# A change to a kernel

A Trainium2 kernel in raw Bass. Each change is traced through the code before it is run; then its result is given, and at the end why.

## The inputs

From the reference program:

~~~python
D_MODEL = 1024
BATCH = 1
SEQ = 512
DEPTH = 1
CHUNK = 64
SUB_CHUNK = 16
HG_DK = 128
HG_HEADS = D_MODEL // HG_DK
HG_DV = D_MODEL // HG_HEADS
HG_FD = HG_HEADS * HG_DK
HG_DI = HG_HEADS * HG_DV
LB_TAIL_LOGIT = 2.0
GM_BLOCK = 128
GM_WIDTH = D_MODEL
GM_GROUPS = 8
GM_CG = GM_WIDTH // GM_GROUPS
D_FF = -(-8 * D_MODEL // (3 * 256)) * 256
IN_WIDTH = 2 * HG_FD + 2 * HG_DI + 2 * GM_WIDTH + 2 * D_MODEL
IN_SPLITS = (HG_FD, 2 * HG_FD, 2 * HG_FD + HG_DI, 2 * HG_FD + 2 * HG_DI,
             2 * HG_FD + 2 * HG_DI + GM_WIDTH, 2 * HG_FD + 2 * HG_DI + 2 * GM_WIDTH,
             2 * HG_FD + 2 * HG_DI + 2 * GM_WIDTH + D_MODEL)
DEEPNORM_ALPHA = (2.0 * DEPTH) ** 0.25
DEEPNORM_BETA = (8.0 * DEPTH) ** -0.25
LN_EPS = 1e-5
RMS_EPS = 1e-6
_first_inputs = first_inputs
_narrow_inputs = first_inputs
DEPTH_2 = 2
HEAD_DIM = 64
ATTN_Q_HEADS = 8
ATTN_KV_HEADS = 2
ATTN_GROUP = ATTN_Q_HEADS // ATTN_KV_HEADS
ATTN_WIDTH = ATTN_Q_HEADS * HEAD_DIM
WINDOW = 128
def setup_inputs(seed=0):
    out = dict(first_inputs(seed))
    for name, value in second_inputs(seed + 1).items():
        if name != "x":
            out[name + "_2"] = value
    return out
def setup_inputs(seed=0):
    import zlib
    import numpy as np
    out = dict(_drawn_inputs(seed))
    spreads = {}
    factors = {'norm1_g_2': 5.833,
     'attn_q_norm_g_2': 200.0,
     'attn_k_norm_g_2': 200.0,
     'attn_sinks_2': 64.0,
     'rwkv_w2_2': 64.0,
     'rwkv_a0_2': 8.0,
     'rwkv_k_k_2': 200.0,
     'rwkv_k_a_2': 8.0,
     'rwkv_lnx_g_2': 200.0,
     'rwkv_lnx_b_2': 200.0,
     'norm2_g_2': 29.341}
    for name, (base, spread) in spreads.items():
        noise = np.random.default_rng([zlib.crc32(name.encode()), seed]).standard_normal(out[name].shape)
        drawn = base * np.exp(spread * noise) if base else spread * noise
        out[name] = jnp.asarray(drawn.astype(out[name].dtype))
    for name, factor in factors.items():
        out[name] = (out[name] * factor).astype(out[name].dtype)
    return out
~~~

## The kernel

This version passes the check below. Parts that the changes do not touch are left out, as marked.

~~~python
from contextlib import ExitStack
import numpy as np
import concourse.bass as bass
from concourse import mybir
F32, F32R = mybir.dt.float32, mybir.dt.float32r
ALU, ACT, AX = mybir.AluOpType, mybir.ActivationFunctionType, mybir.AxisListType
P = 128
T = 512
D = 1024
DT = D // P
FF = 2816
FT = FF // P
LAYERS = 2
HEADS = 8
# ... lines 15 to 19 left out
PAIRS = 4
ALPHA = 2.0 ** 0.25
RWKV_DECAY = float(np.exp(np.float32(-0.5)))
KB = 256
FILLS_1 = 32 + 16 + 4 * 8 + 8 + 44 + 24
FILLS_L = 16 + 32 + 4 + 12 + 4 + 4 + 8 + 44 + 24
# ... lines 26 to 31 stand in the diff
ORDER = "FAAFAAFAAFAA"
FILL_AT = [k for k, x in enumerate(ORDER) if x == "F"]
ADA_AT = [k for k, x in enumerate(ORDER) if x == "A"]
ADA_FIRST = 16
# ... lines 36 to 44 left out
CONST, N_CONST = columns([("ident", 128), ("ones", 128), ("blk1", 128), ("chunk_start", T), ("upper", 64), ("incl", 64),
# ... lines 46 to 55 left out
COND_KB = 108.5
# ... lines 57 to 65 left out
RT_H = {"qr": 0, "kr": 2, "qx": 4, "kz": 6, "t1": 8, "t2": 10, "rs": 12, "kz_t": 14}
RT_A = {"v_t": 0, "st": 2, "state": 6}
MID, MID_FIRST = 44, 32
GATE_B, GATE_A, GATE_C = 20, 28, 36
H_TILE = 48
MID_BANK = [k % 4 for k in range(MID_FIRST)] + [k % 2 for k in range(MID - MID_FIRST)]
SKEW = [MID_BANK.count(b) - MID // 4 for b in range(4)]
def mid_entry(k):
# ... lines 74 to 77 left out
    gate, t = divmod(k - GATE_B, 8)
# ... lines 79 to 85 left out
def build(nc, dram, out, scratch):
    ctx = ExitStack()
    with ctx:
# ... lines 89 to 91 left out
        def sem(name):
            if name not in sems:
                sems[name] = ctx.enter_context(nc.semaphore(name))
            return sems[name]
        FILL = 8 * 128
# ... lines 97 to 99 left out
        H = sb("H", DT * T)
        XH = sb("XH", DT * T, F32R)
        XL = sb("XL", DT * T, F32R)
        con = sb("con", N_CONST)
        par1 = sb("par1", N_PAR1)
        par2 = sb("par2", LAYERS * N_PAR2)
        mod = sb("mod", 48)
        cond = sb("cond", 8)
        lbs = sb("lbs", 16)
        lbt = sb("lbt", 32)
        small = sb("small", 64)
        sb("to_line", 8)
        arena = sb("arena", int(ARENA_KB * KB))
        arena_at = nc.sbuf_base - int(ARENA_KB * KB) * 4
        HH = nc.alloc_sbuf_tensor_at("HH", [P, FT * T], F32R, offset=arena_at)
        HL = nc.alloc_sbuf_tensor_at("HL", [P, FT * T], F32R, offset=arena_at + 4 * FT * T)
        psum = ctx.enter_context(nc.psum_tensor("psum", [P, 8 * 512], F32))
        def A(kb, n=T, at=0):
            lo = int(kb * KB)
            if isinstance(at, int):
                return arena[:, lo + at:lo + at + n]
            return arena[:, bass.ds(lo + at, n)]
        def tile(t, n, at):
            return t[:, at:at + n] if isinstance(at, int) else t[:, bass.ds(at, n)]
        def C(name, n, at=0):
            return tile(con, n, CONST[name] + at)
        def TB(name, n, at=0):
            return A(92, n, TABLE[name] + at)
        def P1(name, at=0, n=1):
            return tile(par1, n, PAR1[name] + at)
        def P2(l, name, at=0, n=1):
            return tile(par2, n, l * N_PAR2 + PAR2[name] + at)
        def bank(b, n=512, at=0):
            return psum[:, 512 * b + at:512 * b + at + n]
# ... lines 134 to 136 left out
        def rt(name, n, at=0):
            if name in RT_A:
                return A(RT_A[name], n, at)
            lo = RT_H[name] * KB + at
            return H[:, lo:lo + n]
# ... lines 142 to 148 stand in the diff
            return ap.rearrange("p (a c) -> p a c", c=c)
        def bc(ap, n):
            return ap.unsqueeze(1).broadcast_to([ap.shape[0], n, ap.shape[1]])
# ... lines 152 to 154 left out
        hi_ready = sem("hi_ready")
        lo_ready = sem("lo_ready")
# ... lines 157 to 176 stand in the diff
            with sp.Fori(0, FILLS_HG // 2) as i:
                for s in range(2):
                    sp.wait_ge(lo_ready, 2 * i + s + 1)
                    entry(2 * i + s + 2, s)
            with sp.Fori(0, HEADS // 2) as i:
                for k in range(12):
# ... lines 183 to 189 stand in the diff
                with sp.Fori(0, (end - first) // 2) as i:
                    for s in range(2):
                        sp.wait_ge(lo_ready, first - 2 + 2 * i + s + 1)
# ... lines 193 to 212 left out
        def _(pool):
            def lo_part(f, j):
                pool.wait_ge(hi_ready, f + 1)
                for part in range(4):
                    to = j * FILL + part * FILL // 4
# ... lines 218 to 229 left out
        def _(pe):
            mm = nc.tensor.matmul
            def blocks(slot, xh, xl, out_ap, cols, tiles, first, last, ready=None, lo_tiles=None):
                n = len(cols)
                for k in range(n):
                    if ready:
                        ready(k)
                    w = slot * FILL + cols[k] * 128
                    x0, l0 = tiles[k] * T, (lo_tiles or tiles)[k] * T
                    ops = [(w_hi, xh, x0), (w_lo, xh, x0), (w_hi, xl, l0)]
                    for o, (wt, xt, x0) in enumerate(ops):
                        ins = mm(out_ap, wt[:, w:w + 128], xt[:, x0:x0 + T],
                                 start=first and k == 0 and o == 0, stop=last and k == n - 1 and o == 2)
                return ins
            def by_pairs(name, n):
                def ready(k):
                    if k % 2 == 0:
# ... lines 247 to 270 stand in the diff
                    pe.wait_ge(lo_ready, f + j + 1)
                    for h in range(2):
                        b = (2 * j + h) % 4
                        pe.wait_ge(chunk_out[b], c + skew * SKEW[b] + j // 2)
                        blocks(j, HH, HL, bank(b), range(4 * h, 4 * h + 4), range(tile0, tile0 + 4), True, True)\
                            .then_inc(fill_done if h else half_done, 1)
            def gemm2816(f, c, value, skew=0):
                with pe.Fori(0, 2) as i:
                    for j in range(12):
                        q, part = divmod(j, 3)
# ... lines 281 to 283 left out
                        if part == 0:
                            pe.wait_ge(chunk_out[q], c + skew * SKEW[q] + i)
                        n = min(8, FT - 8 * part)
                        blocks(j % 4, HH, HL, bank(q), range(n), range(8 * part, 8 * part + n), part == 0, part == 2)\
                            .then_inc(fill_done, 1)
# ... lines 289 to 308 stand in the diff
                    pe.wait_ge(chunk_out[b], c)
            def transposes(b, src, n=4):
# ... lines 311 to 328 stand in the diff
                    q, part = divmod(emitted_1[0], 8)
                    j = q % 4
                    xh, xl = (HH, HL) if q >= 24 else (XH, XL)
                    if part == 0:
                        if q == 24:
                            pe.wait_ge(sem("hg_y"), HEADS)
                        pe.wait_ge(lo_ready, 32 + q + 1)
                        pe.wait_ge(chunk_out[j], 8 + q // 4)
                    ins = blocks(j, xh, xl, bank(j), [part], [part], part == 0, part == 7)
                    if part == 7:
# ... lines 339 to 345 stand in the diff
                    condition_sum(a - 1)
                at_ = ADA_AT[a % 8]
                pe.wait_ge(w_loaded[at_ % 2], arrived(FILLS_HG + 12 * (a // 8), at_))
                for kt in range(DT):
# ... lines 350 to 352 left out
                ins.then_inc(sem("ada_done"), 1)
            def hgrn_head(h):
# ... lines 355 to 358 left out
                transposes(4, lambda k: hg("kdec", 128, 128 * k))
                transposes(5, lambda k: A(60, 128, h * T + 128 * k)).then_inc(sem("hg_tr"), 1)
# ... lines 361 to 367 stand in the diff
                            ins = mm(bank(6, SUB, 64 * cc + SUB * s)[64 * (c % 2):64 * (c % 2) + 64],
# ... lines 369 to 372 left out
                for c in range(NCH - 1):
                    p0, t0 = 64 * (c % 2), 128 * (c // 2)
# ... lines 375 to 391 left out
                mm(bank(7), C("ones", 128), hg("rstd", T), start=True, stop=True).then_inc(sem("hg_var"), 1)
# ... lines 393 to 395 left out
            condition_sum(ADA_LATER - 1).then_inc(sem("ada_done"), 1)
            pe.wait_ge(sem("gm_acc"), 1)
            mm(bank(4), C("ones", 128), A(V_SUM_KB), start=True, stop=True).then_inc(sem("ln_sum"), 1)
# ... lines 399 to 401 left out
            mm(bank(5), C("ones", 128), A(76), start=True, stop=True).then_inc(sem("ln_var"), 1)
# ... lines 403 to 417 left out
            fill_1(24)
# ... lines 419 to 429 stand in the diff
                for j in range(4):
                    pe.wait_ge(lo_ready, f0 + 12 + j + 1)
                    pe.wait_ge(chunk_out[j], c0 + 3 + l * SKEW[j])
                    for k in range(DT):
# ... lines 434 to 438 left out
                def fill(n):
                    for _ in range(n):
                        k, part = divmod(emitted[0], 8)
# ... lines 442 to 446 left out
                            pe.wait_ge(sem("rms_x"), 24 * l + 8 + part + 1)
# ... lines 448 to 490 left out
                two = [(e, p) for e in range(2) for p in range(PAIRS)]
# ... lines 492 to 538 left out
                def step(c, what):
# ... lines 540 to 693 left out
        def _(act):
# ... lines 695 to 707 left out
            def gemm(f, c, n, take=None):
                with act.Fori(0, n // 4) as i:
                    for j in range(4):
                        if take:
                            act.wait_ge(fill_done, f + 4 * i + j + 1)
                            take(i, j, chunk_out[j])
                        hi(f + 4 * i, j, f + 4 * i + LEAD + (0 if isinstance(f, int) and f < 32 else ADA_LATER))
# ... lines 715 to 721 left out
            def ln_exp_tables():
                act.preload_act_table_set("natural_log_exp_and_others")
            def rstd(name, b, scale, eps, out_ap, done):
# ... lines 725 to 733 stand in the diff
            def rms_hi(l, name, t):
                fn(XH[:, t * T:(t + 1) * T], H[:, t * T:(t + 1) * T], ACT.Identity, scale=P2(l, name, t)).then_inc(sem("rms_hi"), 1)
            def residual_rms(f, c, step, skew, l, name):
                ln_exp_tables()
                for t in range(DT):
                    for part in range(step):
                        n = step * t + part
# ... lines 741 to 756 stand in the diff
                    for j in range(4):
                        if j % 2 == 0:
                            act.wait_ge(fill_done, f + 4 * i + j + 1)
                            fn(A(88, T, j // 2 * T), bank(j), ACT.Silu).then_inc(chunk_out[j], 1)
# ... lines 761 to 776 left out
            def first_hi(f):
                act.wait_ge(w_loaded[f % 2], 16 * (f // 2) + 16)
                fn(w_hi[:, f * FILL:(f + 1) * FILL], w_raw[:, (f % 2) * FILL:(f % 2 + 1) * FILL], ACT.Copy).then_inc(hi_ready, 1)
            act.wait_ge(sem("const_in"), 48)
# ... lines 781 to 794 stand in the diff
                fn(hg("lf", T), f, ACT.Ln, scale=lbs[:, h + 8:h + 9], bias=lbs[:, h:h + 1])
                fn(hg("k", T, h % 2 * T), f, ACT.Identity, scale=lbt[:, h:h + 1], bias=lbs[:, h + 8:h + 9]).then_inc(sem("hg_lf"), 1)
# ... lines 797 to 808 left out
            act.wait_ge(sem("cond"), 2)
# ... lines 810 to 813 left out
            for j in range(4):
                act.wait_ge(fill_done, 28 + j + 1)
                take_hgrn(7, j, chunk_out[j])
                if j < FILLS_HG - 28 - LEAD:
# ... lines 818 to 824 stand in the diff
                fn(A(16 if j < 2 else 60, T, (2 * i + j % 2) * T), bank(j), ACT.Copy).then_inc(chunk_out[j], 1)
            def gelu(i):
                nc.scalar.drain()
                for kb in (60, 16):
# ... lines 829 to 846 left out
                fn(hg("rstd", T), bank(5), ACT.Square).then_inc(sem("hg_sq"), 1)
# ... lines 848 to 878 left out
                act.wait_ge(sem("ln_xc"), 4 + q + 1)
                fn(A(76, 2 * T, 2 * q * T), A(60, 2 * T, 2 * q * T), ACT.Square).then_inc(sem("ln_sq"), 1)
            take_gate_a(1)
            ln_exp_tables()
            act.wait_ge(sem("ln_var"), 2)
# ... lines 884 to 909 left out
            def sum_hi(n0):
                def take(i, j):
                    act.wait_ge(sem("mix_sum"), n0 + 4 * i + j + 1)
                    fn(XH[:, bass.ds((4 * i + j) * T, T)], A(60, T, (4 * i + j) * T), ACT.Copy).then_inc(sem("mix_hi"), 1)
                return take
            take = sum_hi(0)
            with act.Fori(0, 2) as i:
# ... lines 917 to 932 stand in the diff
                f0, c0 = l * FILLS_L + FILLS_1, l * (CHUNKS_L // 4) + CHUNKS_1 // 4
                ln_exp_tables()
# ... lines 935 to 948 left out
                    fn(XH[:, t * T:(t + 1) * T], A(U_KB, T, t * T), ACT.Copy).then_inc(sem("rms_hi"), 1)
# ... lines 950 to 1005 left out
                def step(c, what):
# ... lines 1007 to 1051 left out
                fn(at("rs", T), A(12), ACT.Square).then_inc(sem("at_sq"), 1)
# ... lines 1053 to 1083 left out
                    fn(at("rs", T), at("q", T, p * T), ACT.Square).then_inc(sem("at_sq"), 1)
# ... lines 1085 to 1137 left out
                gate = lambda kb, q: fn(A(kb, 2 * T, 2 * q * T), A(kb, 2 * T, 2 * q * T), ACT.Sigmoid).then_inc(sem("gate_s"), 1)
# ... lines 1139 to 1159 left out
        def _(dve):
            tt, ts, stt, cp = nc.vector.tensor_tensor, nc.vector.tensor_scalar, nc.vector.scalar_tensor_tensor, nc.vector.tensor_copy
            def drain():
                nc.vector.drain()
            def lo(dst, src, hi_part):
                return tt(dst, src, hi_part.bitcast(F32), ALU.subtract)
# ... lines 1166 to 1192 stand in the diff
                        k = j // 2
                        dve.wait_ge(chunk_out[j - 1], c + skew * SKEW[j - 1] + i + 1)
                        dve.wait_ge(fill_done, f + 4 * i + j + 1)
                        tt(A(105, T, k * T), bank(j), A(88, T, k * T), ALU.mult).then_inc(chunk_out[j], 1)
# ... lines 1197 to 1212 stand in the diff
                stt(XL[:, s], Ht(t, 1), P2(l, name, t), XH[:, s].bitcast(F32), ALU.mult, ALU.subtract).then_inc(sem("rms_x"), 1)
            def residual_rms(f, step, l, name, n0):
                nc.vector.memset(A(ACC_KB), 0.0)
                for t in range(DT):
# ... lines 1217 to 1224 left out
                ins.then_inc(sem("acc"), 2)
# ... lines 1226 to 1229 left out
            def ffn_rms(f, n0, n1):
                with dve.Fori(0, FT // 2) as i:
                    for j in (1, 3):
# ... lines 1233 to 1241 left out
                        at_ = bass.ds((2 * i + k) * T, T)
                        lo(HL[:, at_], A(105, T, k * T), HH[:, at_]).then_inc(sem("ffn_lo"), 1)
# ... lines 1244 to 1251 stand in the diff
            drain()
            tt(lbt[:, 8:16], P1("lb0", 0, 8), lbt[:, 0:8], ALU.subtract)
            tt(lbt[:, 16:24], P1("lb1", 0, 8), lbt[:, 0:8], ALU.subtract).then_inc(sem("lb_max"), 1)
# ... lines 1255 to 1259 left out
            tt(lbs[:, 0:8], lbt[:, 8:16], lbt[:, 24:32], ALU.mult)
            drain()
            ts(lbs[:, 8:16], lbs[:, 0:8], -1.0, 1.0, ALU.mult, ALU.add)
# ... lines 1263 to 1286 stand in the diff
            nc.vector.memset(hg("st", 512), 0.0)
            def ks_part(s):
# ... lines 1289 to 1304 left out
            def operands(h):
# ... lines 1306 to 1312 left out
                for s in range(4):
                    ins = tt(ks_part(s), ks_part(s), chunks(k)[:, :, :SUB * (s + 1)], ALU.mult)
                ins.then_inc(sem("hg_q"), 1)
# ... lines 1316 to 1322 stand in the diff
                buf = h % 2 * T
                if h < HEADS - 1:
# ... lines 1325 to 1330 left out
                for p0 in (0, 64):
                    r = slice(p0, p0 + 64)
                    ins = tt(chunks(hg("st", T), 128)[r, :, p0:p0 + 64], chunks(bank(6, 256))[r], bc(C("incl", 64)[r], 4), ALU.mult)
                ins.then_inc(sem("hg_st"), 1)
# ... lines 1335 to 1341 stand in the diff
                    ins = stt(hg("state", 128, 128 * c + 128), hg("state", 128, 128 * c), e, bank(4 if c % 2 else 7, 128, 128 * (c // 2)), ALU.mult, ALU.add)
                    if c < NCH - 2:
# ... lines 1344 to 1352 left out
                        drain()
                        tt(A(V_SUM_KB), A(V_SUM_KB), v(t), ALU.add)
# ... lines 1355 to 1360 stand in the diff
                dve.wait_ge(chunk_out[j], 1)
# ... lines 1362 to 1366 left out
            normed(HEADS - 1)
            dve.wait_ge(sem("gm_gelu"), 7)
            for t in range(6, 8):
# ... lines 1370 to 1376 stand in the diff
                stt(xc, bc(bank(4), 2), -1.0 / D, xc, ALU.mult, ALU.add).then_inc(sem("ln_xc"), 1)
            dve.wait_ge(sem("ada_done"), ADA_LATER + 1)
# ... lines 1379 to 1385 stand in the diff
                tt(A(76 + 8 * h, 2 * T), A(76 + 8 * h, 2 * T), A(80 + 8 * h, 2 * T), ALU.add)
# ... lines 1387 to 1390 left out
            dve.wait_ge(sem("ln_rstd"), 2)
# ... lines 1392 to 1414 left out
            for i in range(2):
# ... lines 1416 to 1422 left out
                for j in range(4):
# ... lines 1424 to 1440 stand in the diff
                dve.wait_ge(sem("ln_sq"), 20 + 2 * h + 2)
                tt(A(16 + 8 * h, 2 * T), A(16 + 8 * h, 2 * T), A(20 + 8 * h, 2 * T), ALU.add)
# ... lines 1443 to 1449 stand in the diff
                    dve.wait_ge(fill_done, f)
                    tt(A(12, T, q * T), bank(j), A(R_KB), ALU.mult).then_inc(chunk_out[j], 1)
                def normed(t):
                    stt(A(U_KB, T, t * T), Ht(t, 1), P2(l, "norm1", t), A(R_KB), ALU.mult, ALU.mult).then_inc(sem("rms_u"), 1)
# ... lines 1454 to 1473 left out
                    dve.wait_ge(sem("rms_hi"), 24 * l + 8 + t + 1)
                    s = slice(t * T, (t + 1) * T)
                    lo(XL[:, s], A(U_KB, T, t * T), XH[:, s]).then_inc(sem("rms_x"), 1)
# ... lines 1477 to 1555 left out
                def step(c):
# ... lines 1557 to 1683 left out
def shape_constants():
    con = np.zeros((P, N_CONST), np.float32)
# ... lines 1686 to 1725 left out
def kernel(**inputs):
# ... lines 1727 to 1765 left out
    con, table = shape_constants()
    ln = lambda name: columns_of(a[name][0])
# ... lines 1768 to 1771 left out
    par2 = np.concatenate([np.concatenate(
# ... lines 1773 to 1786 left out
    dram = {k: nc.dram_tensor("in_" + k, v.shape, F32, kind="ExternalInput").ap() for k, v in arrays.items()}
# ... lines 1788 to 1793 left out
~~~

## The check

Each version is built for the chip and then run in the instruction-level simulator with its race detector on. The run must end, and the outputs must be finite and agree with the reference within bounds. A version can fail by a data race, a semaphore race, a deadlock, NaN or inf, wrong values, a read of memory that it has not written, or a refusal by the build. The simulator fills memory that was never written with NaN and refuses most reads of bytes that still belong to an earlier tile.

## Change 1, to the kernel above

~~~diff
--- before.py
+++ after.py
@@ -26,6 +26,8 @@
 LEAD = 4
 FILLS = FILLS_1 + LAYERS * FILLS_L + LEAD
 SQ_KB, ACC_KB = 88, 90
+ROW_KB = 36
+Q_KB, WSUM_KB, MEAN_KB, RSTD_KB, RSTD2_KB = 36, 52, 54, 34, 56
 R_KB, U_KB = 92, 44
 MIX_HI, MIX_LO = (16, 17, 18, 19, 20, 21, 0, 1), range(8, 16)
 FILLS_HG = 34
@@ -142,7 +144,7 @@
         def spill_buffer(k):
             return A((101 if k < MID_FIRST else 8) + 2 * (k % 4))
         def spill_done(l, k):
-            return 16 * ((MID + 2 - k % 4) // 4) * l + 16 * (k // 4) + 16
+            return 16 + 16 * ((MID + 2 - k % 4) // 4) * l + 16 * (k // 4) + 16
         def gate_a(t):
             return A(GATE_A_KB[t])
         def chunks(ap, c=CHUNK):
@@ -157,20 +159,23 @@
         fill_done = sem("fill_done")
         half_done = sem("half_done")
         chunk_out = [sem(f"chunk_out{b}") for b in range(4)]
-        spilled = [sem(f"spilled{j}") for j in range(4)]
+        x_in = spilled = [sem(f"x_in_spilled{j}") for j in range(4)]
         def arrived(r, k):
             return 8 * r + 16 * (k // 2) + 16
         block = ctx.enter_context(nc.Block())
         @block.sync
         def _(sp):
-            sp.dma_start(con[:], dram["con"]).then_inc(sem("const_in"), 16)
+            tail = CONST["cd"]
+            sp.dma_start(con[:, 0:256], dram["con"][:, 0:256]).then_inc(sem("const_in"), 16)
+            sp.dma_start(con[:, tail:], dram["con"][:, tail:]).then_inc(sem("const_in"), 16)
             sp.dma_start(par1[:], dram["par1"]).then_inc(sem("const_in"), 16)
-            sp.dma_start(par2[:], dram["par2"]).then_inc(sem("const_in"), 16)
-            sp.dma_start(H[:], dram["x"]).then_inc(sem("x_in"), 16)
-            for k in range(4):
-                sp.dma_start(A(40 + 16 * k, 16 * KB), dram["w_ada"][k]).then_inc(sem(f"ada_in{min(k, 1)}"), 16)
+            for q in range(4):
+                part = slice(2 * q * T, (2 * q + 2) * T)
+                sp.dma_start(H[:, part], dram["x"][:, part]).then_inc(x_in[q], 16)
             for f in range(2):
                 sp.dma_start(w_raw[:, f * FILL:(f + 1) * FILL], dram["fills"][f]).then_inc(w_loaded[f], 16)
+            for k in range(4):
+                sp.dma_start(A(40 + 16 * k, 16 * KB), dram["w_ada"][k]).then_inc(sem(f"ada_in{k}"), 16)
             def entry(r, s):
                 sp.dma_start(w_raw[:, s * FILL:(s + 1) * FILL],
                              dram["fills"][bass.ds(r, 1)].rearrange("a p n -> (a p) n")).then_inc(w_loaded[s], 16)
@@ -183,7 +188,7 @@
                     if k in FILL_AT:
                         sp.wait_ge(lo_ready, FILLS_HG + 4 * i + FILL_AT.index(k) + 1)
                     else:
-                        sp.wait_ge(sem("ada_done"), 8 * i + ADA_AT.index(k) + 1)
+                        sp.wait_ge(sem("ada_done"), 4 + 8 * i + ADA_AT.index(k) + 1)
                     entry(FILLS_HG + 2 + 12 * i + k, k % 2)
             after = FILLS_HG + 4 * HEADS // 2
             def entries(first, end, more):
@@ -247,24 +252,33 @@
                         pe.wait_ge(sem(name), n + k // 2 + 1)
                 return ready
             def gemm(f, c, n, xh=XH, xl=XL, ready=None, skew=0, tiles=range(8), lo_tiles=None):
-                if isinstance(c, int) and c == 0:
-                    for j in range(4):
-                        pe.wait_ge(lo_ready, j + 1)
-                        blocks(j, xh, xl, bank(j), range(8), range(8), True, True, None if j else ready).then_inc(fill_done, 1)
-                    f, c, n = 4, 1, n - 4
                 with pe.Fori(0, n // 4) as i:
                     for j in range(4):
                         pe.wait_ge(lo_ready, f + 4 * i + j + 1)
                         pe.wait_ge(chunk_out[j], c + skew * SKEW[j] + i)
                         blocks(j, xh, xl, bank(j), range(8), tiles, True, True, None if j else ready, lo_tiles).then_inc(fill_done, 1)
+            def first_two(f, c, skew, ready, tiles=range(DT)):
+                for k in tiles:
+                    if k == 0:
+                        for j in range(2):
+                            pe.wait_ge(chunk_out[j], c + skew * SKEW[j])
+                    ready(k)
+                    for j in range(2):
+                        if k == 0:
+                            pe.wait_ge(lo_ready, f + j + 1)
+                        ins = blocks(j, XH, XL, bank(j), [k], [k], k == 0, k == DT - 1)
+                        if k == DT - 1:
+                            ins.then_inc(fill_done, 1)
+            def next_two(f, c, skew):
+                for j in range(2, 4):
+                    pe.wait_ge(lo_ready, f + j + 1)
+                    if c:
+                        pe.wait_ge(chunk_out[j], c + skew * SKEW[j])
+                    blocks(j, XH, XL, bank(j), range(DT), range(DT), True, True).then_inc(fill_done, 1)
             def gemm_rms(f, c, n, x, norm, skew):
-                for j in range(4):
-                    pe.wait_ge(lo_ready, f + j + 1)
-                    pe.wait_ge(chunk_out[j], c + skew * SKEW[j])
-                    blocks(j, XH, XL, bank(j), range(8), range(8), True, True,
-                           None if j else lambda k: pe.wait_ge(sem("rms_x"), x + k + 1)).then_inc(fill_done, 1)
-                    if j == 0:
-                        sum_of_squares(norm)
+                first_two(f, c, skew, lambda k: pe.wait_ge(sem("rms_x"), x + k + 1))
+                sum_of_squares(norm)
+                next_two(f, c, skew)
                 gemm(f + 4, c + 1, n, skew=skew)
             def gemm512(f, c, tile0, skew, fills=range(4)):
                 for j in fills:
@@ -289,20 +303,16 @@
             def sum_of_squares(n):
                 pe.wait_ge(sem("acc"), 2 * n + 6)
                 mm(bank(5), C("ones", 128), A(ACC_KB), start=True, stop=True).then_inc(sem("rms_var"), 1)
-            def layer_norm(n, src, sq, ready=None, acc=0):
-                if acc:
-                    pe.wait_ge(sem("acc"), acc)
-                    ins = mm(bank(4), C("ones", 128), A(ACC_KB), start=True, stop=True)
-                else:
-                    for t in range(DT):
-                        if ready:
-                            ready(t)
-                        ins = mm(bank(4), C("ones", 128), src(t), start=t == 0, stop=t == DT - 1)
-                ins.then_inc(sem("ln_sum"), 1)
+            def residual_sum(acc):
+                pe.wait_ge(sem("acc"), acc)
+                mm(bank(4), C("ones", 128), A(ACC_KB), start=True, stop=False)
+                pe.wait_ge(sem("acc"), acc + 1)
+                mm(bank(4), C("ones", 128), H[:, (DT - 1) * T:], start=False, stop=True).then_inc(sem("ln_sum"), 1)
+            def squares_sum(n):
                 for t in range(DT):
                     if t % 2 == 0:
                         pe.wait_ge(sem("ln_sq"), 4 * n + t // 2 + 1)
-                    ins = mm(bank(5), C("ones", 128), sq(t), start=t == 0, stop=t == DT - 1)
+                    ins = mm(bank(5), C("ones", 128), A(16, T, t * T), start=t == 0, stop=t == DT - 1)
                 ins.then_inc(sem("ln_var"), 1)
             def all_out(c):
                 for b in range(4):
@@ -311,18 +321,45 @@
                 for k in range(n):
                     ins = nc.tensor.transpose(bank(b, 128, 128 * k), src(k), C("ident", 128))
                 return ins
-            pe.wait_ge(sem("x_in"), 16)
-            layer_norm(0, lambda t: H[:, t * T:(t + 1) * T], lambda t: A(16, T, t * T))
-            pe.wait_ge(sem("cond"), 1)
-            pe.wait_ge(sem("ada_in0"), 16)
-            for t in range(4):
+            pe.wait_ge(sem("const_in"), 48)
+            mm(bank(7, 16), C("ones", 128), P1("ln1_w", 0, 16), start=True, stop=True).then_inc(sem("ada_used"), 1)
+            for t in range(DT):
+                if t % 2 == 0:
+                    pe.wait_ge(x_in[t // 2], 16)
+                ins = mm(bank(4), C("ones", 128), H[:, t * T:(t + 1) * T], start=t == 0, stop=t == DT - 1)
+            ins.then_inc(sem("ln_sum"), 1)
+            squares_sum(0)
+            def condition_rows(k):
+                pe.wait_ge(sem(f"ada_in{k}"), 16)
+                w = A(40 + 16 * k, 16 * KB).rearrange("p (t k c) -> p t k c", k=DT, c=128)
                 for kt in range(DT):
-                    mm(bank(6, 1, t), A(40, 128, (t * DT + kt) * 128), cond[:, kt:kt + 1], start=kt == 0, stop=kt == DT - 1)
+                    g = 32 * (kt % 4)
+                    ins = mm(bank(6 + k % 2)[g:g + 32], A(COND_KB, 32, 32 * kt), w[:, :, kt, :], start=kt < 4, stop=kt >= 4)
+                ins.then_inc(sem("ada_done"), 1)
+            def condition_columns(k):
+                pe.wait_ge(sem("ada_row"), k + 1)
+                for t in range(4):
+                    ins = mm(bank(k, 1, t), A(ROW_KB, 128, k % 2 * T + 128 * t), C("ones", 1), start=True, stop=True)
+                ins.then_inc(sem("ada_used"), 1)
             pe.wait_ge(sem("cond"), 2)
-            for t in range(4, ADA_FIRST):
-                ins = mm(bank(6, 1, t), A(40, 128, t * DT * 128), C("ones", 1), start=True, stop=True)
-            ins.then_inc(sem("ada_used"), 1)
-            gemm(0, 0, 32, ready=by_pairs("ln_x", 0))
+            for k in range(3):
+                condition_rows(k)
+                condition_columns(k)
+            normed_1 = lambda t: pe.wait_ge(sem("ln_x"), t + 1)
+            def half_fill(j, tiles):
+                for t in tiles:
+                    normed_1(t)
+                    blocks(j, XH, XL, bank(j), [t], [t], t == 0, False)
+            pe.wait_ge(lo_ready, 1)
+            half_fill(0, range(4))
+            condition_rows(3)
+            pe.wait_ge(lo_ready, 2)
+            half_fill(1, range(2))
+            condition_columns(3)
+            half_fill(1, range(2, 4))
+            first_two(0, 0, 0, normed_1, range(4, DT))
+            next_two(0, 0, 0)
+            gemm(4, 1, 28)
             emitted_1 = [0]
             def fill_1(n):
                 for _ in range(n):
@@ -339,7 +376,7 @@
                         ins.then_inc(fill_done, 1)
                     emitted_1[0] += 1
             def condition_sum(a):
-                pe.wait_ge(sem("ada_row"), a + 1)
+                pe.wait_ge(sem("ada_row"), 4 + a + 1)
                 return mm(bank(6, 1, 480 + a), hg("rows", 128, a % 4 * 128), C("ones", 1), start=True, stop=True)
             def condition(a):
                 if a:
@@ -361,7 +398,7 @@
                 fill_1(4)
                 pe.wait_ge(sem("hg_q"), 2 * h + 2)
                 if h:
-                    pe.wait_ge(sem("ada_row"), 4 * h)
+                    pe.wait_ge(sem("ada_row"), 4 + 4 * h)
                 for cc in range(NCH // 2):
                     for s in range(4):
                         for c in (2 * cc, 2 * cc + 1):
@@ -419,11 +456,17 @@
             gemm(64, 16, 8)
             gemm(72, 18, 8, HH, HL, ready=by_pairs("gm_lo", 0))
             gemm(80, 20, 8, ready=lambda k: pe.wait_ge(sem("mix_lo"), k + 1))
-            layer_norm(2, None, lambda t: A(16, T, t * T), acc=2)
-            layer_norm(3, lambda t: H[:, t * T:(t + 1) * T], lambda t: A(16, T, t * T), ready=by_pairs("ln_h", 0))
-            gemm(88, 22, 44, ready=by_pairs("ln_x", 4))
+            residual_sum(1)
+            pe.wait_ge(sem("acc"), 3)
+            mm(bank(6), C("ones", 128), A(WSUM_KB), start=True, stop=True).then_inc(sem("ln_sum"), 1)
+            squares_sum(2)
+            squares_sum(3)
+            first_two(88, 22, 0, lambda k: pe.wait_ge(sem("ln_x"), DT + k + 1))
+            next_two(88, 22, 0)
+            gemm(92, 23, 40)
             gemm2816(132, 33, FT)
-            layer_norm(4, None, lambda t: A(16, T, t * T), acc=4)
+            residual_sum(4)
+            squares_sum(4)
             for l in range(LAYERS):
                 f0, c0 = l * FILLS_L + FILLS_1, l * (CHUNKS_L // 4) + CHUNKS_1 // 4
                 gemm_rms(f0, c0, 8, 24 * l, 2 * l, l)
@@ -725,9 +768,6 @@
                 fn(out_ap, bank(b), ACT.Ln, scale=scale, bias=C("eps", 1, eps))
                 nc.scalar.drain()
                 fn(out_ap, out_ap, ACT.Exp, scale=-0.5).then_inc(sem(done), 1)
-            def norm_tail(n):
-                act.wait_ge(sem("ln_var"), n + 1)
-                rstd("ln", 5, 1.0 / D, 0, A(34), "ln_rstd")
             def rms_rstd(n):
                 act.wait_ge(sem("rms_var"), n + 1)
                 rstd("rms", 5, 1.0 / D, 1, A(R_KB), "rms_rstd")
@@ -741,16 +781,13 @@
                         hi(f + n // 4 * 4, n % 4)
                     act.wait_ge(chunk_out[t % 4], c + skew * SKEW[t % 4] + t // 4 + 1)
                     rms_hi(l, name, t)
-            def norm_hi(n, name):
-                for q in range(4):
-                    act.wait_ge(sem(name + "_u"), 4 * n + q + 1)
-                    fn(XH[:, 2 * q * T:(2 * q + 2) * T], A(0, 2 * T, 2 * q * T), ACT.Copy).then_inc(sem(name + "_hi"), 1)
-            def layer_norm(n, xc, sq):
-                ln_exp_tables()
+            def squares(n):
                 for q in range(4):
                     act.wait_ge(sem("ln_xc"), 4 * n + q + 1)
-                    fn(sq(2 * q), xc(2 * q), ACT.Square).then_inc(sem("ln_sq"), 1)
-                norm_tail(n)
+                    fn(A(16, 2 * T, 2 * q * T), A(0, 2 * T, 2 * q * T), ACT.Square).then_inc(sem("ln_sq"), 1)
+            def ln_rstd(n, kb):
+                act.wait_ge(sem("ln_var"), n + 1)
+                rstd("ln", 5, 1.0 / D, 0, A(kb), "ln_rstd")
             def ffn(f, c, n0, skew=0):
                 act.preload_act_table(ACT.Silu)
                 with act.Fori(0, FT // 2) as i:
@@ -781,14 +818,33 @@
             fn(cond[:], P1("c", 0, 8), ACT.Silu).then_inc(sem("cond"), 1)
             act.wait_ge(sem("lb_max"), 1)
             fn(lbt[:, 8:24], lbt[:, 8:24], ACT.Exp).then_inc(sem("lb_exp"), 1)
-            two = lambda kb: (lambda t: A(kb, 2 * T, t * T))
-            layer_norm(0, two(0), two(16))
-            for f in range(4):
+            ln_exp_tables()
+            squares(0)
+            for f in range(2):
                 first_hi(f)
-            norm_hi(0, "ln")
+            ln_rstd(0, RSTD_KB)
+            def rows_out(k):
+                act.wait_ge(sem("ada_done"), k + 1)
+                fn(A(ROW_KB, T, k % 2 * T), bank(6 + k % 2), ACT.Copy).then_inc(sem("ada_row"), 1)
+            def first_x(t):
+                act.wait_ge(sem("ln_u"), t + 1)
+                fn(XH[:, t * T:(t + 1) * T], A(16, T, t * T), ACT.Copy).then_inc(sem("ln_hi"), 1)
+            for k in range(3):
+                rows_out(k)
+            for t in range(4):
+                first_x(t)
+            rows_out(3)
+            first_hi(2)
+            for t in range(4, DT):
+                first_x(t)
+            first_hi(3)
+            tail = CONST["cd"]
+            act.dma_start(con[:, 256:tail], dram["con"][:, 256:tail]).then_inc(sem("const_in"), 16)
+            act.dma_start(par2[:], dram["par2"]).then_inc(sem("const_in"), 16)
             def take_hgrn(i, j, done):
                 kb, func = ((0, ACT.Silu), (16, ACT.Silu), (44, ACT.Sigmoid), (60, ACT.Copy))[j]
                 fn(A(kb, T, i * T), bank(j), func).then_inc(done, 1)
+            act.wait_ge(sem("const_in"), 80)
             gemm(0, 0, 24, take_hgrn)
             def decay_of(h):
                 f = A(44, T, h * T)
@@ -818,7 +874,7 @@
                     hi(28, j, 28 + LEAD)
             ln_exp_tables()
             def row_out(a):
-                act.wait_ge(sem("ada_done"), a + 1)
+                act.wait_ge(sem("ada_done"), 4 + a + 1)
                 fn(hg("rows", 128, a % 4 * 128), bank(6, 128, 256), ACT.Copy).then_inc(sem("ada_row"), 1)
             def take_uv(i, j):
                 act.wait_ge(fill_done, 32 + 4 * i + j + 1)
@@ -917,16 +973,33 @@
                 for j in range(4):
                     hi(72 + 4 * i, j)
                     take(i, j)
+            ln_exp_tables()
             gemm(80, 80, 8)
-            layer_norm(2, two(0), two(16))
-            layer_norm(3, two(0), two(16))
-            norm_hi(1, "ln")
+            squares(2)
+            ln_rstd(2, RSTD_KB)
+            for t in range(DT):
+                act.wait_ge(sem("ln_xc"), 12 + t // 2 + 1)
+                ins = fn(A(16, T, t * T), A(Q_KB, T, t * T), ACT.Square, bias=lbt[:, 16 + t:17 + t])
+                if t % 2:
+                    ins.then_inc(sem("ln_sq"), 1)
+            ln_rstd(3, RSTD2_KB)
+            for t in range(DT):
+                act.wait_ge(sem("ln_u"), DT + t + 1)
+                for to in (A(16, T, t * T), XH[:, t * T:(t + 1) * T]):
+                    ins = fn(to, A(0, T, t * T), ACT.Identity, scale=mod[:, 32 + t:33 + t], bias=mod[:, 24 + t:25 + t])
+                ins.then_inc(sem("ln_hi"), 1)
             ffn(88, 22, 0)
+            ln_exp_tables()
             gemm2816(132)
-            layer_norm(4, two(0), two(16))
-            for t in range(DT):
-                act.wait_ge(sem("ln_h"), 4 + t // 2 + 1)
-                rms_hi(0, "norm1", t)
+            squares(4)
+            ln_rstd(4, RSTD_KB)
+            for q in range(4):
+                act.wait_ge(sem("ln_u"), 2 * DT + q + 1)
+                for t in (2 * q, 2 * q + 1):
+                    fn(H[:, t * T:(t + 1) * T], A(0, T, t * T), ACT.Identity, scale=P1("ln2_w", t), bias=P1("ln2_b", t))
+                nc.scalar.drain()
+                for t in (2 * q, 2 * q + 1):
+                    rms_hi(0, "norm1", t)
             for q in range(4):
                 fn(A(16, 2 * T, 2 * q * T), H[:, 2 * q * T:(2 * q + 2) * T], ACT.Square).then_inc(sem("ln_sq"), 1)
             for l in range(LAYERS):
@@ -1166,27 +1239,15 @@
             def all_out(c):
                 for b in range(4):
                     dve.wait_ge(chunk_out[b], c)
-            def norm_lo(n, name):
+            def centred(n, mean):
+                dve.wait_ge(sem("ln_sum"), mean)
                 for q in range(4):
-                    dve.wait_ge(sem(name + "_hi"), 4 * n + q + 1)
-                    s = slice(2 * q * T, (2 * q + 2) * T)
-                    lo(XL[:, s], A(0, 2 * T, 2 * q * T), XH[:, s]).then_inc(sem(name + "_x"), 1)
-            def layer_norm(n, src, xc, rs, scale, bias, dst, done, modulation=None):
-                dve.wait_ge(sem("ln_sum"), n + 1)
-                for q in range(4):
-                    stt(chunks(xc(2 * q, 2), T), bc(bank(4), 2), -1.0 / D, chunks(src(2 * q, 2), T), ALU.mult, ALU.add).then_inc(sem("ln_xc"), 1)
-                if modulation:
-                    weighted_rows()
-                dve.wait_ge(sem("ln_rstd"), n + 1)
-                for q in range(4):
-                    tt(chunks(xc(2 * q, 2), T), chunks(xc(2 * q, 2), T), bc(rs, 2), ALU.mult)
-                if modulation:
-                    modulation()
-                drain()
-                for t in range(DT):
-                    ins = ts(dst(t, 1), xc(t, 1), scale(t), bias(t), ALU.mult, ALU.add)
-                    if t % 2:
-                        ins.then_inc(sem(done), 1)
+                    stt(chunks(A(0, 2 * T, 2 * q * T), T), bc(bank(4), 2), -1.0 / D, chunks(Ht(2 * q, 2), T), ALU.mult, ALU.add)\
+                        .then_inc(sem("ln_xc"), 1)
+            def low(n, t):
+                dve.wait_ge(sem("ln_hi"), n + t + 1)
+                s = slice(t * T, (t + 1) * T)
+                lo(XL[:, s], A(16, T, t * T), XH[:, s]).then_inc(sem("ln_x"), 1)
             def ffn(f, c, n0, skew=0):
                 with dve.Fori(0, FT // 2) as i:
                     for j in (1, 3):
@@ -1197,16 +1258,27 @@
                         dve.wait_ge(sem("ffn_hi"), n0 + 2 * i + k + 1)
                         at_ = bass.ds((2 * i + k) * T, T)
                         lo(HL[:, at_], A(105, T, k * T), HH[:, at_]).then_inc(sem("ffn_lo"), 1)
-            def residual(f, c, n, step, scale):
-                nc.vector.memset(A(ACC_KB), 0.0)
-                with dve.Fori(0, 2) as i:
-                    for j in range(4):
-                        dve.wait_ge(fill_done, f + step * (4 * i + j + 1))
-                        h = H[:, bass.ds((4 * i + j) * T, T)]
-                        stt(h, bank(j), scale(4 * i + j), h, ALU.mult, ALU.add).then_inc(chunk_out[j], 1)
-                        drain()
-                        ins = tt(A(ACC_KB), A(ACC_KB), h, ALU.add)
-                    ins.then_inc(sem("acc"), 1)
+            def residual(f, step, gate, weighted=False):
+                for t in range(DT):
+                    h = Ht(t, 1)
+                    dve.wait_ge(fill_done, f + step * (t + 1))
+                    ins = stt(h, bank(t % 4), mod[:, gate + t:gate + t + 1], h, ALU.mult, ALU.add)
+                    ins.then_inc(chunk_out[t % 4], 1)
+                    drain()
+                    if 0 < t < DT - 1:
+                        ins = tt(A(ACC_KB), A(ACC_KB) if t > 1 else Ht(0, 1), h, ALU.add)
+                        if t == DT - 2:
+                            ins.then_inc(sem("acc"), 1)
+                    if t == DT - 1:
+                        cp(small[:, 48:49], small[:, 48:49]).then_inc(sem("acc"), 1)
+                    if weighted:
+                        w = lbt[:, 8 + t:9 + t]
+                        if t == 0:
+                            ins = ts(A(WSUM_KB), h, w, None, ALU.mult)
+                        else:
+                            ins = stt(A(WSUM_KB), h, w, A(WSUM_KB), ALU.mult, ALU.add)
+                        if t == DT - 1:
+                            ins.then_inc(sem("acc"), 1)
             def rms_lo(l, name, n0, t):
                 dve.wait_ge(sem("rms_hi"), n0 + t + 1)
                 s = slice(t * T, (t + 1) * T)
@@ -1244,8 +1316,6 @@
                         drain()
             def Ht(t, n):
                 return H[:, t * T:(t + n) * T]
-            def at_kb(kb):
-                return lambda t, n: A(kb, n * T, t * T)
             nc.vector.memset(small[:], 0.0)
             dve.wait_ge(sem("const_in"), 48)
             tt(lbt[:, 0:8], P1("lb0", 0, 8), P1("lb1", 0, 8), ALU.max)
@@ -1263,24 +1333,36 @@
             drain()
             ts(lbt[:, 0:8], lbs[:, 8:16], -1.0, None, ALU.mult)
             nc.vector.memset(A(COND_KB, 256), 0.0)
-            def weighted_rows():
-                w = A(40 + 16, (ADA_FIRST - 4) * D).rearrange("p (t k c) -> p t k c", k=DT, c=128)
-                dve.wait_ge(sem("cond"), 1)
+            dve.wait_ge(sem("cond"), 1)
+            drain()
+            cp(A(COND_KB, 256).rearrange("p (k c) -> p k c", c=32)[:, :, 0], cond[:]).then_inc(sem("cond"), 1)
+            ts(lbt[:, 8:16], P1("ln1_w", 0, 8), 1.0 / D, None, ALU.mult)
+            dve.wait_ge(sem("ada_used"), 1)
+            nc.vector.reduce_sum(lbt[:, 24:26], bank(7, 16).rearrange("p (a t) -> p a t", t=8), AX.X)
+            drain()
+            ts(lbt[:, 24:25], lbt[:, 24:25], -1.0 / D / D, None, ALU.mult)
+            ts(lbt[:, 25:26], lbt[:, 25:26], 1.0 / D, None, ALU.mult)
+            drain()
+            ts(lbt[:, 16:24], P1("ln1_b", 0, 8), lbt[:, 25:26], None, ALU.subtract)
+            centred(0, 1)
+            dve.wait_ge(sem("ln_rstd"), 1)
+            for q in range(4):
+                x = chunks(A(0, 2 * T, 2 * q * T), T)
+                tt(x, x, bc(A(RSTD_KB), 2), ALU.mult)
+            for k in range(4):
+                dve.wait_ge(sem("ada_used"), k + 2)
+                tt(mod[:, 4 * k:4 * k + 4], bank(k, 4), P1("b_ada", 4 * k, 4), ALU.add)
+                if k < 2:
+                    continue
                 drain()
-                cp(A(COND_KB, 256).rearrange("p (k c) -> p k c", c=32)[:, :, 0], cond[:])
-                dve.wait_ge(sem("ada_in1"), 48)
-                ts(w[:, :, 0, :], w[:, :, 0, :], cond[:, 0:1], None, ALU.mult)
-                for kt in range(1, DT):
-                    drain()
-                    ins = stt(w[:, :, 0, :], w[:, :, kt, :], cond[:, kt:kt + 1], w[:, :, 0, :], ALU.mult, ALU.add)
-                ins.then_inc(sem("cond"), 1)
-            def modulation():
-                dve.wait_ge(sem("ada_used"), 1)
-                tt(mod[:, 0:ADA_FIRST], bank(6, ADA_FIRST), P1("b_ada", 0, ADA_FIRST), ALU.add)
+                ts(mod[:, 4 * k:4 * k + 4], mod[:, 4 * k:4 * k + 4], 1.0, None, ALU.add)
                 drain()
-                ts(mod[:, 8:16], mod[:, 8:16], 1.0, None, ALU.add)
-            layer_norm(0, Ht, at_kb(0), A(34), lambda t: mod[:, 8 + t:9 + t], lambda t: mod[:, t:t + 1], at_kb(0), "ln_u", modulation)
-            norm_lo(0, "ln")
+                t0 = 4 * (k - 2)
+                for t in range(t0, t0 + 4):
+                    ts(A(16, T, t * T), A(0, T, t * T), mod[:, 8 + t:9 + t], mod[:, t:t + 1], ALU.mult, ALU.add).then_inc(sem("ln_u"), 1)
+                    if t > t0:
+                        low(0, t - 1)
+                low(0, t0 + 3)
             ts(H[:], H[:], ALPHA, None, ALU.mult)
             nc.vector.memset(hg("ks", 2048), 0.0)
             nc.vector.memset(hg("state", 128), 0.0)
@@ -1316,7 +1398,7 @@
             def normed(h):
                 dve.wait_ge(sem("hg_rstd"), h + 1)
                 tt(hg("o", T), hg("o", T), hg("rstd", T), ALU.mult).then_inc(sem("hg_out"), 1)
-            def low(h):
+            def head_low(h):
                 dve.wait_ge(sem("hg_hi"), h + 1)
                 lo(HL[:, h * T:h * T + T], hg("o", T), HH[:, h * T:h * T + T]).then_inc(sem("hg_y"), 1)
             def hgrn_head(h):
@@ -1335,7 +1417,7 @@
                 if h < HEADS - 1:
                     exponents(h + 1)
                 if h:
-                    low(h - 1)
+                    head_low(h - 1)
                 dve.wait_ge(sem("hg_u"), h + 1)
                 for c in range(NCH - 1):
                     e = hg("e1", T, buf)[:, c * CHUNK + CHUNK - 1:c * CHUNK + CHUNK]
@@ -1355,6 +1437,7 @@
                 drain()
                 dve.wait_ge(sem("hg_sq"), h + 1)
                 stt(hg("o", T), bank(5), P1("hg_w"), A(16, T, h * T), ALU.mult, ALU.mult).then_inc(sem("hg_og"), 1)
+            dve.wait_ge(sem("const_in"), 80)
             sums(0)
             exponents(0)
             for j in range(4):
@@ -1370,7 +1453,7 @@
                 ins = tt(A(V_SUM_KB), A(V_SUM_KB), A(60, T, t * T), ALU.add)
                 drain()
             ins.then_inc(sem("gm_acc"), 1)
-            low(HEADS - 1)
+            head_low(HEADS - 1)
             dve.wait_ge(sem("ln_sum"), 2)
             for q in range(4):
                 xc = chunks(A(60, 2 * T, 2 * q * T), T)
@@ -1379,7 +1462,7 @@
             tt(mod[:, ADA_FIRST:48], bank(6, ADA_LATER, 480), P1("b_ada", ADA_FIRST, ADA_LATER), ALU.add)
             drain()
             ts(mod[:, 32:40], mod[:, 32:40], 1.0, None, ALU.add)
-            dve.wait_ge(sem("const_in"), 80)
+            dve.wait_ge(sem("const_in"), 112)
             nc.vector.memset(chunks(A(32, 1024), 128)[64:128, :, 0:64], 0.0).then_inc(sem("gm_mask"), 1)
             for h in range(2):
                 dve.wait_ge(sem("ln_sq"), 4 + 2 * h + 2)
@@ -1424,17 +1507,39 @@
                     k = (4 * i + j) * T
                     dve.wait_ge(sem("mix_hi"), 4 * i + j + 1)
                     lo(XL[:, k:k + T], A(60, T, k), XH[:, k:k + T]).then_inc(sem("mix_lo"), 1)
-            residual(80, 80, 8, 1, lambda c: mod[:, bass.ds(c + 16, 1)])
+            residual(80, 1, 16, True)
+            centred(2, 3)
+            dve.wait_ge(sem("ln_sum"), 4)
+            wmean, mean, r0, r1 = A(WSUM_KB), A(MEAN_KB), A(RSTD_KB), A(RSTD2_KB)
+            cp(mean, bank(6))
             drain()
-            layer_norm(2, Ht, at_kb(0), A(34), lambda t: P1("ln1_w", t), lambda t: P1("ln1_b", t), Ht, "ln_h")
-            layer_norm(3, Ht, at_kb(0), A(34), lambda t: mod[:, 32 + t:33 + t], lambda t: mod[:, 24 + t:25 + t], at_kb(0), "ln_u")
-            norm_lo(1, "ln")
+            stt(mean, bank(4), lbt[:, 24:25], mean, ALU.mult, ALU.add)
+            drain()
+            for t in range(DT):
+                stt(A(Q_KB, T, t * T), A(0, T, t * T), P1("ln1_w", t), mean, ALU.mult, ALU.subtract)
+            drain()
+            dve.wait_ge(sem("ln_rstd"), 3)
+            for q in range(4):
+                x = chunks(A(Q_KB, 2 * T, 2 * q * T), T)
+                tt(x, x, bc(r0, 2), ALU.mult).then_inc(sem("ln_xc"), 1)
+            tt(mean, mean, r0, ALU.mult)
+            dve.wait_ge(sem("ln_rstd"), 4)
+            for t in range(DT):
+                stt(A(0, T, t * T), A(Q_KB, T, t * T), lbt[:, 16 + t:17 + t], r1, ALU.add, ALU.mult).then_inc(sem("ln_u"), 1)
+                if t:
+                    low(DT, t - 1)
+            low(DT, DT - 1)
+            for t in range(DT):
+                stt(Ht(t, 1), A(Q_KB, T, t * T), P1("ln1_b", t), mean, ALU.add, ALU.add)
+            drain()
             ts(H[:], H[:], ALPHA, None, ALU.mult)
             ffn(88, 22, 0)
-            residual(132, 132, 8, 3, lambda c: mod[:, bass.ds(c + 40, 1)])
-            drain()
-            layer_norm(4, Ht, at_kb(0), A(34), lambda t: P1("ln2_w", t), lambda t: P1("ln2_b", t), Ht, "ln_h")
-            drain()
+            residual(132, 3, 40)
+            centred(4, 5)
+            dve.wait_ge(sem("ln_rstd"), 5)
+            for q in range(4):
+                x = chunks(A(0, 2 * T, 2 * q * T), T)
+                tt(x, x, bc(A(RSTD_KB), 2), ALU.mult).then_inc(sem("ln_u"), 1)
             for t in range(DT):
                 rms_lo(0, "norm1", 0, t)
             for h in range(2):
@@ -1443,7 +1548,7 @@
             drain()
             tt(A(16, 2 * T), A(16, 2 * T), A(24, 2 * T), ALU.add)
             drain()
-            tt(A(ACC_KB), A(16), A(16, T, T), ALU.add).then_inc(sem("acc"), 2)
+            tt(A(ACC_KB), A(16), A(16, T, T), ALU.add).then_inc(sem("acc"), 1)
             for l in range(LAYERS):
                 f0, c0 = l * FILLS_L + FILLS_1, l * (CHUNKS_L // 4) + CHUNKS_1 // 4
                 def take(q, j, f):
~~~

### Trace

1. Hunks in order.
- Constants: `ROW_KB`, `Q_KB` 36-52, `WSUM_KB` 52, `MEAN_KB` 54, `RSTD_KB` 34, `RSTD2_KB` 56.
- `spill_done` gains 16; `x_in` and `spilled` share four semaphores.
- SP: `con` in two pieces plus `par1` (`const_in` 48), `H` in quarters, `w_ada` on `ada_in0..3`; the `ada_done` wait gains 4.
- PE: `first_two`/`next_two`, `residual_sum`, `squares_sum`, condition rows in banks 6/7 and columns in banks 0-3, `half_fill`.
- PE: condition counts gain 4; norms 2, 3, 4 change.
- ACT: `squares`, `ln_rstd`, `rows_out`, `first_x`, two DMAs (`const_in` 80), a fused norm 3, and `H` written by ACT.
- DVE: `centred`, `low`, unrolled `residual` with `WSUM`, early mod, algebra in `lbt[:, 8:26]`, the `const_in` wait 112, and a final `acc` increment of 1.

2. Loads. `const_in` gets 3 x 16 = 48, the value that PE, ACT and DVE await. Columns 0:256 hold `ident` and `ones`, so the first PE matmuls have their operand. The ACT pair brings 80, awaited by ACT and DVE before HGRN. The later wait moves from 80 to 112, which is the same 32 above its base. Whether `eps` lies at or after `cd` is in a left-out line, as is the issue point of the last 32. `x_in[q]` reaches 16 before spills, and `spill_done` adds that 16 for every `k`.

3. Is bank 7 overwritten before DVE has read the weight sums? DVE increments `cond` to 2 before its `reduce_sum(lbt[:, 24:26], bank(7, 16)...)`, so `pe.wait_ge(sem("cond"), 2)` does not protect it. PE first runs `squares_sum(0)`, however, whose `ln_sq` comes from ACT after `ln_xc`, and `ln_xc` comes from `centred(0, 1)`, behind the `reduce_sum` and two drains. `condition_rows(1)` follows all of that. Closed.

4. Condition rows. For kt = 0..3, g = 0, 32, 64, 96 with `start`; kt = 4..7 accumulate in the same quadrants. The Trainium skill's PSUM page makes the cleared region bank x quadrant on trn2, so the four groups do not clear each other. The output is 32 partitions x 512 and the moving operand 4 x 128 = 512. Only column 0 of each 32-column group is nonzero, and `condition_columns` sums over partitions against ones, which gives all eight partial products.
Row slots: k=2 reuses slot 0. ACT waits `ada_done` 3, and `condition_rows(2)` follows `condition_columns(0)` on PE, whose matmuls complete in order. Banks 6/7 are reused after `ada_row` 1 and 2. All close.

5. Can the start deadlock? ACT does rows 0, 1, 2. DVE passes `ada_used` 2, 3, 4 and emits `ln_u` 1..4. ACT emits `ln_hi` 1..4, DVE `ln_x` 1..4. PE finishes `half_fill(0, range(4))`, then row 3. ACT takes row 3, PE makes column 3 (`ada_used` 5), and DVE goes on to tiles 4..7. Fills 0 and 1 had their high parts made before `ln_rstd(0)`. Fill 2 loads after `lo_ready` 1 and fill 3 after 2. No cycle.

6. Do the fills hit unread condition columns? Bank 0 is written after `ln_x` 1, which DVE makes after reading banks 0, 1 and 2. Bank 3 is filled in `next_two`, after `ln_x` 8, while its column is read before tile 4. `first_two(0, 0, 0, normed_1, range(4, DT))` continues with `start` false and stops at k=7.

7. Counts on `ada_done`. The first rows add 4. SP and `row_out` gain 4, and `condition_sum` and the head wait gain 4 on `ada_row`. DVE still has `dve.wait_ge(sem("ada_done"), ADA_LATER + 1)`, which is 33, while the final value is 4 + 32 + 1 = 37. Is bank 6 at 480 read too early? Just before, DVE executes `dve.wait_ge(sem("ln_sum"), 2)`. PE raises that to 2 with the bank 4 matmul, issued after `condition_sum(ADA_LATER - 1).then_inc(...)`. The TensorE page states that matmuls complete in program order, so at `ln_sum` 2 all 37 increments and all columns are present. The low threshold is stale but harmless.

8. Norm counters. `ln_sum`: 1, GM 2, residual 3, weighted 4, last 5. `ln_var` and `ln_rstd` reach 5. `ln_xc`: 4, 8, 12, 16, 20; `ln_sq` the same and then 24, matching `20 + 2 * h + 2`. `ln_u`: 8, 16, 20; `ln_hi` and `ln_x`: 8, 16. `acc`: 1, 2, 3 in the first residual, 4, 5 in the second, then 6, which is `2 * n + 6` at n=0.

9. `residual` by hand. t=0 updates H0; t=1 writes `ACC` = H0 + h1; t=6 completes seven tiles and increments `acc`; t=7 drains, and `cp(small...)` signals that H7 is in place. PE adds `ACC` and H7 into bank 4. Each `WSUM` step is separated from its predecessor by the next tile's `drain()`, and the `ACC` steps likewise. No in-place read is left open.

10. Algebra. `lbt[:, 8:16]` is w/D. Bank 6 plus bank 4 times -sum(w)/D² is the mean of w·xc. Q = w·xc - mean, then Q·r0; the Square bias is b - mean(b), so bank 5 holds the second variance. A(0) = (Q·r0 + bias)·r1. H = Q·r0 + b + mean·r0, the first norm's output, then ALPHA. Dropping the direct second mean is exact. `lbt[:, 0:8]`, read by HGRN, is untouched.

11. Regions. Does `WSUM` at 52 overwrite HL (44-88) while gemm 72 reads it? It is first written after `fill_done` 81, and fills 72-79 precede that on PE. Q is written later still. ACT rewrites A(16) only after `ln_var` 3, then 4, so PE has finished each reading. Bank 5 for norm 3 needs `ln_sq` 13, after ACT's read of norm 2. HH writes in the FFN need DVE's product, issued after the last read of Q and mean. The in-place `tt(mean, mean, r0...)` precedes `ln_u` on DVE, and DVE then waits for the `ln_hi` built on it before the final H expressions.

12. Tail and layers. `ln_u` 17..20 precede the H writes by ACT; PE's last H read is before `ln_sum` 5. A `drain()` separates those writes from `rms_hi`, and DVE reads H after `rms_hi`. `gemm_rms` now needs two fills before the sum of squares; four slots are prepared ahead by `LEAD`, and the prior chunk releases do not need the new fills. What the left-out layer lines wait on cannot be checked.

13. Weighing. No printed line gives a certain fault. The riskiest new access is DVE's late read of bank 6 under the stale `ada_done` threshold, closed by `dve.wait_ge(sem("ln_sum"), 2)`. Next is bank 7, closed by the `ln_xc`/`ln_sq` chain. The remaining doubt is the hidden placement of `eps` and the hidden gates. The forecast is a pass.

Verdict before the run: it passes the check (chance of passing: 80 in 100).

### Result

The version passed the check. It also gave the right result on a Trainium2 chip.

## Why change 1 passed

A near version failed with a data race:

~~~text
RaceCondition: Single-core race (core 0)
READ(arena) without proper synchronization with prior op WRITE(arena) which is DVE instruction #374, but this READ is only synchronized with DVE instructions through #373.
Prior Instruction I-17099 : DVE TensorScalarPtr out=[dt.float32@arena_set+9216:[[28032, 128], [1, 512]]] in=[dt.float32@arena_set:[[28032, 128], [1, 512]], dt.float32@par1_set+105:[[137, 128], [1, 1]], dt.float32@arena_set+13824:[[28032, 128], [1, 512]]] op0=AluOpType.mult reverse0=False op1=AluOpType.subtract reverse1=False apply_transpose=False is_tensor_scalar_addr=False is_scalar_tensor_tensor=True is_tensor_tensor_scan=False negate_second_output=False 
[cut]
~~~

From that version to this one:

~~~diff
--- before.py
+++ after.py
@@ -1518,4 +1518,5 @@
             for t in range(DT):
                 stt(A(Q_KB, T, t * T), A(0, T, t * T), P1("ln1_w", t), mean, ALU.mult, ALU.subtract)
+            drain()
             dve.wait_ge(sem("ln_rstd"), 3)
             for q in range(4):
~~~

The easiest place to break is the new norm algebra on DVE. Eight `stt(A(Q_KB, T, t * T), ...)` write Q, and `tt(x, x, bc(r0, 2), ALU.mult)` then reads it in place. The `drain()` after the `stt` loop orders the pair. The wait that follows, `dve.wait_ge(sem("ln_rstd"), 3)`, cannot: ACT raises that count from the squares of `A(0)`, which does not depend on Q.

The near version differs only by that `drain()`. Its message names DVE #374, a write at arena offset 9216 = 36 x 256, tile 0 of `Q_KB`. Its inputs are arena offset 0, `par1`, and 13824 = 54 x 256, which is `MEAN_KB`. Synchronization reached only #373, in keeping with the drain before the loop. The reader is cut off; it is likely the first `tt`, which covers tiles 0 and 1.

The rule comes from the message: DVE queue order is not accepted as ordering a read after a write. The Trainium skill's VectorE page measures such stale reads between consecutive operations, but says one intervening DVE operation removes them. Six more Q writes stand between tile 1 and its likely reader, so harm to the near version on a chip is unclear, not run.

The trace in hindsight. The forecast was right, but no step tested the Q write-to-read pair. Step 10 checked the algebra only, and step 11 dated Q and `mean` without the `drain()` after the Q loop. Step 13 is false in "riskiest new access is DVE's late read of bank 6": that read and its wait are unchanged lines; among the new accesses the Q read, closed by the `drain()`, is the one that the near run shows to fail. The recounts hold: `ada_done` 4 + 32 + 1 = 37, `acc` 1 to 6, `ln_sum` 5, `ln_sq` 24. Steps 2, 12 and 13 left open the place of `eps` and the hidden layer gates; the pass settles both for this version. Step 12's remark on `LEAD` and chunk releases rested on left-out lines.

To carry over. When a rewrite adds a chain of DVE operations over one buffer, find for each read the `drain()` or the wait that depends on its last write; a wait on another engine's count helps only if that count is raised behind an increment made by the write or by a later DVE instruction.
